# A change to a kernel

A Trainium2 kernel in raw Bass. Each change is traced through the code before it is run; then its result is given, and at the end why.

## The inputs

From the reference program:

~~~python
D_MODEL = 1024
BATCH = 1
SEQ = 512
DEPTH = 2
CTX_LEN = 256
GRID_W = 64
N_MIXERS = 3
EXPAND = 2
D_INNER = EXPAND * D_MODEL
EPS = 1e-6
DIFF_DH = 64
DIFF_VDH = 2 * DIFF_DH
DIFF_HEADS = D_INNER // DIFF_VDH
ATTN_QBLOCK = 128
ROPE_THETA = 10000.0
NA_DH = 64
NA_HEADS = D_INNER // NA_DH
NA_WIN_H = 8
NA_WIN_W = 16
NA_QCB = NA_WIN_W
NA_BAND = 2 * NA_WIN_W
NA_NCB = GRID_W // NA_QCB
MLSTM_HEADS = 4
MLSTM_DH = D_INNER // MLSTM_HEADS
MLSTM_CONV = 4
MLSTM_CONV_PAD = (2, 1)
QKV_BLOCK = 4
QKV_NBLK = D_INNER // QKV_BLOCK
MLSTM_CHUNK = 64
F32 = jnp.float32
CHUNK = 64
N_META = 16
PAD = 2 * CHUNK - N_META
LEAD = PAD + N_META
Q_BLOCK = 128
N_A_LAYERS = DEPTH // 2
N_B_LAYERS = DEPTH - N_A_LAYERS
NEG = -1e30
DN_HEADS = D_MODEL // 128
DN_DK = 128
DN_DV = 128
DN_KW = DN_HEADS * DN_DK
DN_VW = DN_HEADS * DN_DV
CONV_K = 4
MLA_HEADS = D_MODEL // 128
QK_NOPE = 128
QK_ROPE = 64
QK_DIM = QK_NOPE + QK_ROPE
V_HEAD = 128
MLA_VW = MLA_HEADS * V_HEAD
KV_RANK = D_MODEL // 4
def setup_inputs(seed=0):
    out = dict(first_inputs(seed))
    for name, value in second_inputs(seed + 1).items():
        if name != "x":
            out[name + "_2"] = value
    return out
def setup_inputs(seed=0):
    import zlib
    import numpy as np
    out = dict(_drawn_inputs(seed))
    spreads = {}
    factors = {'mod_b': 2.733,
     'norm_g': 8.0,
     'a_qn_g': 8.0,
     'a_kn_g': 8.0,
     'a_lam': 8.0,
     'a_subln_g': 8.0,
     'b_qn_g': 8.0,
     'b_kn_g': 8.0,
     'b_rpb': 8.0,
     'a_norm_2': 6.797,
     'a_o_gain_2': 8.0,
     'kv_norm_2': 8.0,
     'kv_latent_norm_2': 8.0,
     'k_gain_2': 8.0,
     'b_norm_2': 8.0,
     'b_q_latent_norm_2': 8.0,
     'b_q_gain_2': 8.0}
    for name, (base, spread) in spreads.items():
        noise = np.random.default_rng([zlib.crc32(name.encode()), seed]).standard_normal(out[name].shape)
        drawn = base * np.exp(spread * noise) if base else spread * noise
        out[name] = jnp.asarray(drawn.astype(out[name].dtype))
    for name, factor in factors.items():
        out[name] = (out[name] * factor).astype(out[name].dtype)
    return out
~~~

## The kernel

This version passes the check below. Parts that the changes do not touch are left out, as marked.

~~~python
from contextlib import ExitStack
import numpy as np
import concourse.bass as bass
from concourse import mybir
F32 = mybir.dt.float32
BF16 = mybir.dt.bfloat16
ALU = mybir.AluOpType
ACT = mybir.ActivationFunctionType
AX_X = mybir.AxisListType.X
P = 128
D = 1024
KD = D // P
# ... lines 13 to 284 left out
class DiffMixer:
# ... lines 286 to 387 left out
    def tensor(self, pe):
        nc, s = self.nc, self.s
        def project(x, a0, a1):
            b, t = x // NT, x % NT
            if a0 == 0:
                if t == 0:
                    pe.wait_ge(self.w_loaded[b % 2], 16 * (b // 2 + 1))
                if x >= 2:
                    pe.wait_ge(self.evac, x - 1)
            w = s.w[:, b % 2, :].rearrange("p (a n) -> p a n", a=KD)
            for a in range(a0, a1):
                ins = nc.tensor.matmul(s.psP[:, x % 2, :], s.uT[:, a, t * P:(t + 1) * P], w[:, a, :],
                                       start=(a == 0), stop=(a == KD - 1))
            if a1 == KD:
                ins.then_inc(self.done, 1)
# ... lines 403 to 485 left out
        for i, x, y in self.turns():
            if i == 0:
                pe.wait_ge(opening.late_rows, len(opening.late_place))
            if i is not None:
                scores(i)
            if x is not None:
                opening.tensor_before(pe, x)
                project(x, 0, 6)
            if y is not None:
                out_part(y, 0, 6)
            if i is not None:
# ... lines 497 to 499 left out
            if x is not None:
                project(x, 6, KD)
                opening.tensor_after(pe, x)
            if y is not None:
                out_part(y, 6, KD)
            if i is not None:
# ... lines 506 to 513 left out
    def scalar(self, act):
# ... lines 515 to 557 left out
        for i, x, y in self.turns():
# ... lines 559 to 565 left out
            if last is not None:
                squares(last)
            if i is not None:
                exponentials(i)
            if x is not None and x >= 2:
                copy_heads(x - 2)
            if i is not None:
# ... lines 573 to 618 left out
    def vector(self, dve):
# ... lines 620 to 651 left out
        def evacuate(x):
# ... lines 653 to 657 left out
            elif kind == "z":
# ... lines 659 to 714 left out
        for i, x, y in self.turns():
# ... lines 716 to 719 left out
            if i is None:
                opening.late_vector(dve, x)
            last = self.STEPS - 1 if y == 0 else (x - 1 if x else None)
            heads = last is not None and self.step(last)[1] in "kq"
            if i is not None:
# ... lines 725 to 727 left out
            if i is not None:
                weights(i)
            if last is not None:
# ... lines 731 to 1040 left out
class NearMixer:
# ... lines 1042 to 1147 left out
    def load(self, sp, b, n):
# ... lines 1149 to 1152 left out
        elif b:
# ... lines 1154 to 1205 left out
    def tensor(self, pe, order, table_out):
        nc, s, norm, H = self.nc, self.s, self.norm, self.H
        def project(m):
            j, a = divmod(m, 4)
            x, p = j // 7, self.ORDER[j % 7]
            g, kind, pr = self.step(x)
            b, first, _ = self.chunk(x)
            if a == 0:
                if j >= 4:
                    pe.wait_ge(self.parts, self.read(j - 4))
                if first and p in (1, 2, 3):
                    pe.wait_ge(self.w_in_sem[p - 1], 16 * (b + 1))
                if first and p in (6, 7, 4):
                    pe.wait_ge(self.ts, 4 * b + {6: 2, 7: 3, 4: 4}[p])
                if b == 0:
                    if p == 1:
                        pe.wait_ge(norm.dve_done, 2 * pr + 1)
                    elif p == 2:
                        pe.wait_ge(norm.act_done, 2 * pr + 1)
                    elif p in (6, 3, 7):
                        pe.wait_ge(norm.sums, 4 * pr + {6: 2, 3: 3, 7: 4}[p])
                    elif p == 4:
                        pe.wait_ge(norm.act_done, 2 * pr + 2)
            if p in (1, 2, 4, 7):
                k, t = {1: (a, 0), 2: (4 + a, 0), 4: (4 + a, 1), 7: (a, 1)}[p]
                tokens = s.uT[:, k, :].rearrange("p (i t n) -> p i t n", t=2, n=P)[:, :, t, :]
            else:
                tokens = s.us[:, {5: 0, 6: 1, 3: 2}[p], a, :, :]
            if p in (1, 2, 3, 7):
                k, c = {1: (a, 0), 2: (4 + a, 0), 3: (4 + a, 1), 7: (a, 1)}[p]
                w = s.w[:, k, H * c:H * (c + 1)]
            else:
                w = s.wt[:, {5: 0, 6: 1, 4: 2}[p], a, :]
            if kind == "z":
                lhsT, rhs = w[:, pr * P:(pr + 1) * P], tokens[:, 0:2, :]
                out = s.psP[:, j % 4, 0:H].rearrange("p (i n) -> p i n", n=P)
            else:
                lhsT, rhs, out = tokens[:, pr, :], w, s.psP[:, j % 4, 0:H]
            ins = nc.tensor.matmul(out, lhsT, rhs, start=(a == 0), stop=(a == 3))
            if a == 3:
                ins.then_inc(self.done, 1)
# ... lines 1247 to 1261 left out
        def products(m0, m1):
            for m in range(m0, m1):
                if m < self.PRODUCTS:
                    project(m)
# ... lines 1266 to 1438 left out
    def weight_sum(self, dve, b, n):
# ... lines 1440 to 1447 left out
        elif n == 2:
# ... lines 1449 to 1451 left out
        elif n == 3:
# ... lines 1453 to 1472 left out
    def add_part(self, dve, j):
# ... lines 1474 to 1488 left out
        elif p == 2:
            dve.wait_ge(self.parts, n + 1)
            nc.vector.tensor_tensor(c11, part, ps, ALU.add).then_inc(self.parts, 1)
        elif p == 6:
            nc.vector.tensor_tensor(part, part, ps, ALU.add).then_inc(self.parts, 1)
        elif p == 5:
            dve.wait_ge(self.parts, n + 3)
            nc.vector.tensor_tensor(c22, part, ps, ALU.add).then_inc(self.parts, 1)
        elif p == 3:
            dve.wait_ge(self.parts, n + 4)
            nc.vector.tensor_tensor(c12, c22, ps, ALU.add).then_inc(self.parts, 1)
        elif p == 7:
# ... lines 1501 to 1505 left out
    def add_parts(self, dve, i, early):
        for j in (self.early if early else self.late)[i]:
# ... lines 1508 to 1513 left out
            elif first and p in (2, 6):
# ... lines 1515 to 1520 left out
            elif n:
# ... lines 1522 to 1845 left out
                ins = nc.vector.tensor_scalar(s.uT[:, b, chunk_cols(t)], self.place(t, b), self.gcol[:, b:b + 1], None, ALU.mult)
            ve.done(ins, "uT%d" % t)
        normed(0)
        for t in range(1, CH):
            normed(t)
            evacuate(t - 1)
        evacuate(LT)
        dve.wait_ge(te.sem, te.at("taps"))
        ve.done(nc.vector.tensor_copy(s.cw[:, :, :, :].rearrange("p c h k -> p (c h k)"), s.ps[:, 4, 0:96]), "cw")
        dve.wait_ge(self.const_in, 16 * self.N_CONST)
        chain.mark(nc.vector.tensor_scalar(self.gain, self.gain, 0.5, None, ALU.mult))
        chain.mark(nc.vector.tensor_copy(s.neg[:, :], self.neg))
    def gates_T(self, pe):
        nc, s, ac, te = self.nc, self.s, self.ac, self.te
        pe.wait_ge(ac.sem, ac.at("gates"))
        pe.wait_ge(self.ve.sem, self.ve.at("memsets"))
        for t in range(CH):
            ins = nc.tensor.transpose(s.ps[0:chunk_len(t), 7, t * 16:(t + 1) * 16], self.gates[:, chunk_cols(t)],
                                      s.ident[0:16, 0:16])
        te.done(ins, "gates_T")
    def vector_gates(self, dve):
        nc, s, te, ac, ve, row, chain = self.nc, self.s, self.te, self.ac, self.ve, self.row, self.chain
        dve.wait_ge(te.sem, te.at("gates_T"))
        ve.done(nc.vector.tensor_tensor(row(TMP), self.ba_ps[:, 1], self.dtb.unsqueeze(2).to_broadcast([P, NH, CH]), ALU.add), "x")
        dve.wait_ge(ve.sem, ve.at("x"))
        chain.step(nc.vector.tensor_scalar(row(G), row(TMP), -1.0, None, ALU.mult))
        ve.done(nc.vector.tensor_tensor(row(G), row(G), row(TMP), ALU.min), "absx")
        dve.wait_ge(ac.sem, ac.at("exp_alog"))
        ve.done(nc.vector.tensor_scalar(row(G), row(G), 1.0, None, ALU.add), "onep")
        dve.wait_ge(ac.sem, ac.at("ln"))
        chain.step(nc.vector.scalar_tensor_tensor(row(G), row(TMP), 0.0, row(G), ALU.max, ALU.add))
        ve.done(nc.vector.scalar_tensor_tensor(row(G), row(G), -1.0, self.alog.unsqueeze(2).to_broadcast([P, NH, CH]),
                                               ALU.mult, ALU.mult), "gmul")
        dve.wait_ge(ve.sem, ve.at("gmul"))
        ve.done(nc.vector.tensor_scalar(s.sm[:, G, :, 0], s.sm[:, G, :, 0], self.valid, None, ALU.mult), "g")
        ve.done(nc.vector.tensor_scalar(row(BETA), row(BETA), 0.5, 0.5, ALU.mult, ALU.add), "beta")
    def scalar_gates(self, act):
        nc, ve, row = self.nc, self.ve, self.row
        ac = self.ac
        act.wait_ge(ve.sem, ve.at("x"))
        ac.done(nc.scalar.activation(row(BETA), self.ba_ps[:, 0], ACT.Tanh, scale=0.5), "beta_tanh")
        act.wait_ge(ve.sem, ve.at("absx"))
        ac.done(nc.scalar.activation(row(G), row(G), ACT.Exp), "exp_x")
        act.wait_ge(self.const_in, 16 * self.N_CONST)
        ac.done(nc.scalar.activation(self.alog, self.alog, ACT.Exp), "exp_alog")
        act.wait_ge(ve.sem, ve.at("onep"))
        ac.done(nc.scalar.activation(row(G), row(G), ACT.Ln), "ln")
    def gate_sums(self, pe):
        nc, s, ac, ve, te = self.nc, self.s, self.ac, self.ve, self.te
        pe.wait_ge(ve.sem, ve.at("g"))
        g = self.row(G).rearrange("p h t -> p (h t)")
        nc.tensor.matmul(s.ps[:, 6, 0:NH * CH], s.masks[:, 0, :], g, start=True, stop=True)
        te.done(nc.tensor.matmul(s.ps[:, 6, NH * CH:2 * NH * CH], s.masks[:, LEVELS + 1, :], g, start=True, stop=True), "sums")
    def vector_decays(self, dve):
        nc, s, te, ac, ve, row, chain = self.nc, self.s, self.te, self.ac, self.ve, self.row, self.chain
        dve.wait_ge(te.sem, te.at("sums"))
        ve.done(nc.vector.tensor_copy(row(GC), self.sums_ps[:, 0]), "gc")
        dve.wait_ge(ve.sem, ve.at("gc"))
        ve.done(nc.vector.tensor_tensor(row(GL), self.sums_ps[:, 1], row(GC), ALU.subtract), "gdec")
        dve.wait_ge(ac.sem, ac.at("egl"))
        chain.mark(nc.vector.memset(row(QUARTER), 0.25))
        chain.mark(nc.vector.tensor_scalar(row(NBETA), row(BETA), -1.0, None, ALU.mult))
        chain.mark(nc.vector.tensor_scalar(row(NGC), row(GC), -1.0, None, ALU.mult))
        chain.mark(nc.vector.tensor_scalar(row(EG), row(EG), 0.5, None, ALU.mult))
        chain.mark(nc.vector.memset(s.ps[:, 6, 0:2 * CH], 0.0))
        chain.settle()
        ve.done(nc.vector.tensor_scalar(row(EDEC), row(EDEC), 0.5, None, ALU.mult), "facs")
    def scalar_decays(self, act):
        nc, ve, row = self.nc, self.ve, self.row
        ac = self.ac
        act.wait_ge(ve.sem, ve.at("gdec"))
        ac.done(nc.scalar.activation(row(EG), row(GC), ACT.Exp), "eg")
        ac.done(nc.scalar.activation(row(EDEC), row(GL), ACT.Exp), "edec")
        ac.done(nc.scalar.activation(row(EGL), self.sums_ps[:, 1], ACT.Exp), "egl")
    def gates_done(self, pe):
        pe.wait_ge(self.ve.sem, self.ve.at("facs"))
def load_head(sp, dst, w, h, w_in):
    for i in range(4):
        cols = slice((h + i * NH) * P, (h + i * NH + 1) * P)
        sp.dma_start(dst[:, :, i, :], w[:, cols].rearrange("(a p) n -> p a n", p=P)).then_inc(w_in[h % 2], 16)
# ... lines 1926 to 1931 stand in the diff
    def __init__(self, nc, sem, s, a, h2, h3, w_in, prepare):
        self.nc, self.s, self.a, self.h2, self.h3, self.w_in = nc, s, a, h2, h3, w_in
        self.prepare = prepare
        names = ("z", "z_copied", "conv", "conv_tanh", "silu", "gate_tanh", "gated_z")
        (self.z, self.zc, self.cn, self.ct, self.si, self.gt, self.gz) = (sem("dh_" + n) for n in names)
        names = ("squares", "square_sums", "sums_eps", "rstd", "factors", "log_decays", "decays", "kk",
                 "system", "kq", "attention", "keys_T", "keys_scaled", "values_T", "values_scaled", "first_level",
                 "first_inverse_T", "first_inverse", "first_copied")
        (self.sq, self.sm, self.se, self.rs, self.fa, self.gr, self.dm, self.kk, self.lt, self.kq, self.at,
         self.tk, self.kd, self.tv, self.vb, self.b1, self.x1, self.x1T, self.x1c) = (sem("df_" + n) for n in names)
        names = ("level", "bx", "bx_copied", "x", "xT", "x_subtracted", "xT_subtracted", "u0", "u0_scaled", "wT",
                 "wT_copied")
        (self.bt, self.bx, self.bc, self.xx, self.xt, self.xs, self.xts, self.u0, self.u0s, self.wd,
         self.wdc) = (sem("ds_" + n) for n in names)
        names = ("state_products", "u", "outputs", "state", "outputs_copied", "squares", "rstd_order", "rstd", "scaled",
                 "scaled_T", "gated")
        (self.ws, self.us, self.oo, self.st, self.oc, self.os, self.cr, self.cs, self.y, self.yT,
         self.fin) = (sem("dc_" + n) for n in names)
        self.wo_in, self.pm, self.pa, self.stored = (sem("do_" + n) for n in ("w_in", "part", "added", "stored"))
        self.parts = [(n, t, 0, NH - 2) for t in range(1, CH) for n in range(2)]
        self.rest = [(n, 0, 0, NH) for n in range(2)] + [(n, t, NH - 2, NH) for t in range(1, CH) for n in range(2)]
        self.OPEN = 7
        self.begun = [(k, e) for e in range(NH - 1) for k in range(2)] + [(k, NH - 2) for k in range(2, self.OPEN)]
        self.main = slice(N_META, TOK)
        self.first = slice(0, N_META)
    def turns(self):
        return range(-2, NH + 1)
    def heads(self, i):
        return [h if 0 <= h < NH else None for h in (i, i + 1, i + 2, i - 1)]
    def part_at(self, i, g):
        q = {1: 0, 3: 1, 4: 2, 5: 3, 7: 4, 9: 5, 10: 6, 11: 7}
        return q.get(g) if i == NH - 1 else None
    def level(self, g):
        return 2 + g // 2
    def out_bank(self, q):
        k = q - len(self.parts)
        return 4 + q % 3 if k < 0 else k % self.OPEN
    def chunks(self, l):
        return range(int(2 ** (l - 1) >= N_META), CH)
    def place(self, main, first, t):
        ps = self.s.ps
        return ps[0:N_META, first[0], first[1]:first[1] + N_META] if t == 0 else ps[:, main, (t - 1) * P:t * P]
    def sync(self, sp):
        s, w = self.s, self.a["a_w_in_2"][0]
        for h in range(2, NH):
            sp.wait_ge(self.z, 8 * (h - 1))
            load_head(sp, s.w[h % 2], w, h, self.w_in)
        w_out = self.a["a_w_out_2"][0].rearrange("(h p) n -> p h n", p=P)
        for n in range(2):
            sp.wait_ge(self.z, 8 * (NH - 1 + n))
            sp.dma_start(s.wo[n], w_out[:, :, n * BANK:(n + 1) * BANK]).then_inc(self.wo_in, 16)
        for k, (n, t, _, _) in enumerate(self.rest):
            sp.wait_ge(self.pa, len(self.parts) + k + 1)
            cols, r = slice(n * BANK, (n + 1) * BANK), chunk_cols(t)
            sp.dma_start(self.h3[r, cols], s.rows[0:chunk_len(t), t, cols]).then_inc(self.stored, 16)
# ... lines 1987 to 1997 stand in the diff
                    pe.wait_ge(self.zc, 6 * h0 + x0 + 1)
# ... lines 1999 to 2008 stand in the diff
            pe.wait_ge(self.sq, 2 * h + 2)
            if h:
                pe.wait_ge(self.x1c, h)
            if h >= 2:
                pe.wait_ge(self.u0s, h - 1)
            for r in range(2):
                for t in range(CH):
                    ins = nc.tensor.matmul(ps[0:chunk_len(t), 6, r * CH + t:r * CH + t + 1], s.sq[:, r, chunk_cols(t)],
                                           s.masks[:, LEVELS + 1, 0:1], start=True, stop=True)
            ins.then_inc(self.sm, 1)
        def log_decays(h):
            pe.wait_ge(self.se, h + 1)
            for t in range(CH):
                n = chunk_len(t)
                out = self.place(5, (6, P), t)
                nc.tensor.matmul(out, s.ident16[0:n, 0:n], s.neg[0:n, 0:n], start=True, stop=False)
                ins = nc.tensor.matmul(out, s.sm[0:n, G, h, t:t + 1].to_broadcast([n, n]), s.masks[0:n, 0, 0:n],
                                       start=False, stop=True)
            ins.then_inc(self.gr, 1)
        def key_products(h):
            pe.wait_ge(self.dm, h + 1)
            for t in range(CH):
                k = s.ck[:, h % 2, chunk_cols(t)]
                ins = nc.tensor.matmul(self.place(5, (6, P), t), k, k, start=True, stop=True)
            ins.then_inc(self.kk, 1)
        def query_products(h):
            pe.wait_ge(self.lt, h + 1)
            for t in range(CH):
                ins = nc.tensor.matmul(self.place(5, (6, P), t), s.ck[:, h % 2, chunk_cols(t)], s.cq[:, h % 4, chunk_cols(t)],
                                       start=True, stop=True)
            ins.then_inc(self.kq, 1)
        def token_rows(src, done):
            for t in range(CH):
                n = chunk_len(t)
                out = ps[0:N_META, 6, P:2 * P] if t == 0 else ps[:, 5, (t - 1) * P:t * P]
                ins = nc.tensor.transpose(out, src[:, chunk_cols(t)], s.ident[:, :])
            ins.then_inc(done, 1)
        def keys_T(h):
            pe.wait_ge(self.at, h + 1)
            token_rows(s.ck[:, h % 2, :], self.tk)
        def values_T(h):
            pe.wait_ge(self.kd, h + 1)
            pe.wait_ge(self.si, 3 * h + 3)
            token_rows(s.cv[:, h % 2, :], self.tv)
        def first_inverse(h):
            pe.wait_ge(self.vb, h + 1)
            pe.wait_ge(self.x1, h + 1)
            for t in range(CH):
                n = chunk_len(t)
                ins = nc.tensor.transpose(self.place(5, (6, P), t), s.XT[0:n, h % 2, chunk_cols(t)], s.ident[0:n, 0:n])
            ins.then_inc(self.x1T, 1)
        fold = {0: sums, 1: log_decays, 2: key_products, 4: query_products, 6: keys_T, 8: values_T, 10: first_inverse}
        def level_products(h, l):
            pe.wait_ge(self.bt, 6 * h + l - 1)
            if l == 2:
                pe.wait_ge(self.x1c, h + 1)
                if h:
                    pe.wait_ge(self.xts, 6 * h)
            else:
                pe.wait_ge(self.xs, 5 * h + l - 2)
                pe.wait_ge(self.xts, 6 * h + l - 2)
            for t in self.chunks(l):
                n, cols = chunk_len(t), chunk_cols(t)
                ins = nc.tensor.matmul(self.place(0, (3, 0), t), s.BT[0:n, cols], s.X[0:n, h % 2, cols], start=True, stop=True)
            ins.then_inc(self.bx, 1)
        def inverse_products(h, l):
            pe.wait_ge(self.bc, 6 * h + l - 1)
            if l == 2 and h:
                pe.wait_ge(self.wdc, h)
                pe.wait_ge(self.u0s, h)
            def x_product(t):
                n, cols = chunk_len(t), chunk_cols(t)
                return nc.tensor.matmul(self.place(1, (3, 16), t), s.XT[0:n, h % 2, cols], s.BX[0:n, cols],
                                        start=True, stop=True)
            def xT_product(t):
                n, cols = chunk_len(t), chunk_cols(t)
                return nc.tensor.matmul(self.place(2, (3, 32), t), s.BX[0:n, cols], s.XT[0:n, h % 2, cols],
                                        start=True, stop=True)
            if self.chunks(l)[0] == 0:
                x_product(0)
# ... lines 2089 to 2108 left out
                ins = nc.tensor.matmul(ps[:, 1, (t - 1) * P:t * P], s.kbe[:, h % 2, (t - 1) * P:t * P],
                                       s.XT[:, h % 2, chunk_cols(t)], start=True, stop=True)
            ins.then_inc(self.wd, 1)
        def scan(h, kind, t):
            n, j = chunk_len(t), CH * h + t
            rows = slice(0, n)
            if kind == "w":
                pe.wait_ge(self.oc, j)
                if t == 1:
                    pe.wait_ge(self.wdc, h + 1)
                nc.tensor.matmul(ps[:, 7, 0:P], s.wdT[:, (t - 1) * P:t * P], s.state[:, :], start=True, stop=True
                                 ).then_inc(self.ws, 1)
                return
            if t == 0:
                pe.wait_ge(self.u0s, h + 1)
                if h:
                    pe.wait_ge(self.fin, CH * h)
                u = s.u0[0:n, 0:P]
            else:
                pe.wait_ge(self.us, LT * h + t)
                if t >= 2:
                    pe.wait_ge(self.fin, CH * h + t - 1)
                u = s.u[:, t % 2, :]
                nc.tensor.matmul(ps[:, 7, P:2 * P], s.cq[:, h % 4, chunk_cols(t)], s.state[:, :], start=True, stop=True)
            if t < LT:
                nc.tensor.matmul(ps[:, 7, 2 * P:3 * P], s.kd[rows, h % 3, t * P:(t + 1) * P], u, start=True, stop=True)
            nc.tensor.matmul(ps[rows, 7, 0:P], s.attT[rows, h % 3, chunk_cols(t)], u, start=True, stop=True
                             ).then_inc(self.oo, 1)
        def gated_T(h, t):
            n, j = chunk_len(t), CH * h + t
            pe.wait_ge(self.y, j + 1)
            pe.wait_ge(self.oc, CH * h + min(t + 2, CH))
            if t == 4:
                pe.wait_ge(self.fin, j)
            nc.tensor.transpose(ps[:, 7, 3 * P:3 * P + n], s.y[0:n, t % 2, :], s.ident[0:n, 0:n]).then_inc(self.yT, 1)
        def begin_rest(j):
            k, e = self.begun[j]
            n, t, e0, _ = self.rest[k]
            if j == 0:
                pe.wait_ge(self.wdc, NH)
                pe.wait_ge(self.u0s, NH)
                pe.wait_ge(self.bc, 6 * NH)
                pe.wait_ge(self.xts, 6 * NH)
                pe.wait_ge(self.pa, len(self.parts))
            nc.tensor.matmul(ps[0:chunk_len(t), self.out_bank(len(self.parts) + k), :], s.yT[:, e, chunk_cols(t)],
                             s.wo[n][:, e, :], start=(e == e0), stop=False)
        def end_rest(k):
            n, t, e0, e1 = self.rest[k]
            if k >= self.OPEN:
                pe.wait_ge(self.pa, len(self.parts) + k - self.OPEN + 1)
            for e in range(e0 if k >= self.OPEN else e1 - 1, e1):
                ins = nc.tensor.matmul(ps[0:chunk_len(t), self.out_bank(len(self.parts) + k), :], s.yT[:, e, chunk_cols(t)],
                                       s.wo[n][:, e, :], start=(e == e0), stop=(e == e1 - 1))
            ins.then_inc(self.pm, 1)
        def out_products(k, n, t, e0, e1):
            b = self.out_bank(k)
            if k >= 3:
                pe.wait_ge(self.pa, k - 2)
            elif k == 0:
                pe.wait_ge(self.wo_in, 32)
                pe.wait_ge(self.gz, 2 * NH)
            else:
                pe.wait_ge(self.x1c, NH)
            m = chunk_len(t)
            for e in range(e0, e1):
                ins = nc.tensor.matmul(ps[0:m, b, :], s.yT[:, e, chunk_cols(t)], s.wo[n][:, e, :], start=(e == e0),
                                       stop=(e == e1 - 1))
            ins.then_inc(self.pm, 1)
        for i in self.turns():
            hs, hf, hp, hc = self.heads(i)
            for g in range(self.SLOTS):
                if hs is not None:
                    (inverse_products if g % 2 else level_products)(hs, self.level(g))
                if hc is not None:
                    if g in self.GATED_T:
                        gated_T(hc, self.GATED_T[g])
                    if g in self.SCAN:
                        scan(hc, *self.SCAN[g])
                    if hc == NH - 1:
                        for j in range(2 * g, min(2 * g + 2, len(self.begun))):
# ... lines 2189 to 2195 stand in the diff
                    if hp == 0 and self.PIECE[g] == 3:
                        self.prepare.gate_sums(pe)
                q = self.part_at(i, g)
                if q is not None:
                    out_products(q, *self.parts[q])
            if hs is not None:
                solved_products(hs)
        pe.wait_ge(self.fin, CH * NH)
        for k in range(len(self.rest)):
            end_rest(k)
    def scalar(self, act):
        nc, s = self.nc, self.s
        ps = s.ps
        half = TOK // 2
        def copy_piece(h, x):
            i, part = divmod(x, 2)
            act.wait_ge(self.z, 8 * h + x + 1)
            if i < 3:
                if h:
                    act.wait_ge(self.cn, 12 * (h - 1) + 4 * (i + 1))
                nc.scalar.copy(s.zp[:, i, 3 + part * half:3 + (part + 1) * half], ps[:, 4, 0:half]).then_inc(self.zc, 1)
            else:
                if h:
                    act.wait_ge(self.gz, 2 * (h - 1) + part + 1)
                nc.scalar.activation(s.thg[:, part * half:(part + 1) * half], ps[:, 4, 0:half], ACT.Tanh, scale=0.5
                                     ).then_inc(self.gt, 1)
        def tanh(h, i):
            act.wait_ge(self.cn, 12 * h + 4 * (i + 1))
            if 3 * h + i:
                act.wait_ge(self.si, 3 * h + i)
            nc.scalar.activation(s.th[:, :], s.ct[:, (3 * h + i) % 2, :], ACT.Tanh, scale=0.5).then_inc(self.ct, 1)
        def squares(h, r):
            act.wait_ge(self.si, 3 * h + r + 1)
            if h:
                act.wait_ge(self.sm, h)
            x = s.cq[:, h % 4, :] if r == 0 else s.ck[:, h % 2, :]
            nc.scalar.activation(s.sq[:, r, :], x, ACT.Square, scale=0.5).then_inc(self.sq, 1)
        def decays(h):
            act.wait_ge(self.gr, h + 1)
            if h:
                act.wait_ge(self.at, h)
            for t in range(CH):
                n = chunk_len(t)
                ins = nc.scalar.activation(s.dm[0:n, chunk_cols(t)], self.place_of(t), ACT.Exp, bias=s.sm[0:n, NGC, h, t:t + 1])
            ins.then_inc(self.dm, 1)
        def copy_first(h):
            act.wait_ge(self.x1T, h + 1)
            if h >= 2:
                act.wait_ge(self.bx, 6 * (h - 1))
            nc.scalar.copy(s.X[0:N_META, h % 2, self.first], self.place_of(0))
            nc.scalar.copy(s.X[:, h % 2, self.main], ps[:, 5, :]).then_inc(self.x1c, 1)
        def copy_level(h, l):
            act.wait_ge(self.bx, 6 * h + l - 1)
            if 6 * h + l > 2:
                act.wait_ge(self.xt, 6 * h + l - 2)
            if self.chunks(l)[0] == 0:
                nc.scalar.copy(s.BX[0:N_META, self.first], ps[0:N_META, 3, 0:N_META])
            nc.scalar.copy(s.BX[:, self.main], ps[:, 0, :]).then_inc(self.bc, 1)
        def copy_wT(h):
            act.wait_ge(self.wd, h + 1)
            if h:
                act.wait_ge(self.ws, LT * h)
            nc.scalar.copy(s.wdT[:, :], ps[:, 1, :]).then_inc(self.wdc, 1)
        def out_squares(h, t):
            n, j = chunk_len(t), CH * h + t
            act.wait_ge(self.oc, j + 1)
            if j:
                act.wait_ge(self.os, j)
            if j >= 2:
                act.wait_ge(self.cs, j - 1)
            nc.scalar.activation(s.dump[0:n], s.o[0:n, t % 2, :], ACT.Square, scale=s.fac[0:n, h % 4, FS_ROW, t:t + 1],
                                 accum_out=s.tiny[0:n, 64 + j % 2:65 + j % 2]).then_inc(self.os, 1)
        for i in self.turns():
            hs, hf, hp, hc = self.heads(i)
            for g in range(self.SLOTS):
                if hs is not None and g % 2 == 0:
                    copy_level(hs, self.level(g))
                if hc is not None and g in self.SCAN and self.SCAN[g][0] == "o":
                    out_squares(hc, self.SCAN[g][1])
                if hf is not None:
                    if g == 1:
                        decays(hf)
# ... lines 2278 to 2289 stand in the diff
                        squares(hp, g - 8)
            if hs is not None:
                copy_wT(hs)
    def place_of(self, t):
        return self.place(5, (6, P), t)
    def gpsimd(self, pool):
        nc, s = self.nc, self.s
        def rstd(h):
            rs = s.tiny[:, 10:20]
            pool.wait_ge(self.se, h + 1)
            if h:
                pool.wait_ge(self.fa, 5 * h)
            nc.gpsimd.tensor_tensor(rs, s.tiny[:, 0:10], s.half[:, :], ALU.pow).then_inc(self.rs, 1)
        def out_rstd(h, t):
            n, j = chunk_len(t), CH * h + t
            x = s.tiny[0:n, 68 + j % 2:69 + j % 2]
            pool.wait_ge(self.os, j + 1)
            if j >= 2:
                pool.wait_ge(self.y, j - 1)
            nc.gpsimd.tensor_tensor(x, s.tiny[0:n, 64 + j % 2:65 + j % 2], s.eps[0:n, 0:1], ALU.add).then_inc(self.cr, 1)
            pool.wait_ge(self.cr, 2 * j + 1)
            nc.gpsimd.tensor_tensor(x, x, s.half[0:n, 0:1], ALU.pow).then_inc(self.cr, 1)
            pool.wait_ge(self.cr, 2 * j + 2)
            nc.gpsimd.tensor_tensor(x, x, s.fac[0:n, h % 4, FQ_ROW, t:t + 1], ALU.mult).then_inc(self.cs, 1)
        for i in self.turns():
            hs, hf, hp, hc = self.heads(i)
            for g in range(self.SLOTS):
                if hc is not None and g in self.SCAN and self.SCAN[g][0] == "o":
                    out_rstd(hc, self.SCAN[g][1])
                if hf is not None and g == 0:
                    rstd(hf)
    def vector(self, dve):
        nc, s = self.nc, self.s
        ps = s.ps
        half = TOK // 2
        main, first = self.main, self.first
        by_chunk = lambda x: x.rearrange("p (t d) -> p t d", d=P)
        mask = lambda l: s.masks[:, l:l + 1, :].to_broadcast([P, LT, P])
        def conv(h, i, k):
            out = s.ct[:, (3 * h + i) % 2, :]
            j = 12 * h + 4 * i + 3 - k
            if k == 3:
                dve.wait_ge(self.zc, 6 * h + 2 * i + 2)
                if 3 * h + i >= 2:
                    dve.wait_ge(self.si, 3 * h + i - 1)
                nc.vector.tensor_scalar(out, s.zp[:, i, 3:3 + TOK], s.cw[:, i, h, 3:4], None, ALU.mult).then_inc(self.cn, 1)
            else:
                dve.wait_ge(self.cn, j)
                nc.vector.scalar_tensor_tensor(out, s.zp[:, i, k:k + TOK], s.cw[:, i, h, k:k + 1], out, ALU.mult,
                                               ALU.add).then_inc(self.cn, 1)
        def silu(h, i):
            out = (s.cq[:, h % 4, :], s.ck[:, h % 2, :], s.cv[:, h % 2, :])[i]
            dve.wait_ge(self.ct, 3 * h + i + 1)
            if i == 0 and h >= 4:
                dve.wait_ge(self.oo, CH * (h - 3))
            if i == 1 and h >= 2:
                dve.wait_ge(self.tk, h - 1)
            if i == 2 and h >= 2:
                dve.wait_ge(self.tv, h - 1)
            nc.vector.scalar_tensor_tensor(out, s.th[:, :], 1.0, s.ct[:, (3 * h + i) % 2, :], ALU.add, ALU.mult
                                           ).then_inc(self.si, 1)
        def gate(h, part):
            dve.wait_ge(self.gt, 2 * h + part + 1)
            cols = slice(part * half, (part + 1) * half)
            nc.vector.scalar_tensor_tensor(s.yT[:, h, cols], s.thg[:, cols], 1.0, ps[:, 4, 0:half], ALU.add, ALU.mult
                                           ).then_inc(self.gz, 1)
        def sums(h):
            dve.wait_ge(self.sm, h + 1)
            if h:
                dve.wait_ge(self.rs, h)
                dve.wait_ge(self.fa, 5 * h)
            nc.vector.tensor_scalar(s.tiny[:, 0:10], ps[:, 6, 0:10], EPS, None, ALU.add).then_inc(self.se, 1)
        def factors(h):
            f = s.fac[:, h % 4, :, :]
            rq, rk, k2 = s.tiny[:, 10:15], s.tiny[:, 15:20], s.tiny[:, 5:10]
            dve.wait_ge(self.rs, h + 1)
            if h >= 4:
                dve.wait_ge(self.y, CH * (h - 3))
                dve.wait_ge(self.cs, CH * (h - 3))
            nc.vector.tensor_tensor(f[:, 0:4, :], s.sm[:, 0:4, h, :], rk.unsqueeze(1).to_broadcast([P, 4, CH]), ALU.mult
# ... lines 2370 to 2387 left out
        def first_level(h):
            dve.wait_ge(self.lt, h + 1)
            nc.vector.tensor_tensor(s.B1[0:N_META, first], s.LT[0:N_META, h % 2, first], s.masks[0:N_META, 1, 0:N_META], ALU.mult)
            nc.vector.tensor_tensor(by_chunk(s.B1[:, main]), by_chunk(s.LT[:, h % 2, main]), mask(1), ALU.mult
                                    ).then_inc(self.b1, 1)
        def first_inverse(h):
            dve.wait_ge(self.b1, h + 1)
# ... lines 2395 to 2490 left out
        for i in self.turns():
            hs, hf, hp, hc = self.heads(i)
            for g in range(self.SLOTS):
                if hp is not None and g == self.SLOTS - 1:
                    gate(hp, 0)
                if hs is not None:
                    if g % 2:
                        inverse(hs, self.level(g))
                    elif g < self.SLOTS - 2:
                        level(hs, self.level(g) + 1)
                if hc is not None:
# ... lines 2502 to 2507 left out
                if hf is not None:
# ... lines 2509 to 2516 left out
                if hp == 0 and g == 3:
                    self.prepare.vector_gates(dve)
                if hp == 0 and g == 7:
                    self.prepare.vector_decays(dve)
                if hp is not None:
                    for at, x in ((4, 0), (6, 1), (10, 2)):
                        if g in (at, at + 1):
                            for k in (3, 2) if g == at else (1, 0):
                                conv(hp, x, k)
                    if g in (6, 8):
                        silu(hp, (g - 6) // 2)
                q = self.part_at(i, g)
                if q is not None:
                    out_add(q, *self.parts[q][0:2])
            if hf is not None:
                level(hf, 2)
            if hs is not None:
# ... lines 2534 to 2536 left out
def delta_layer(nc, sem, s, a, h2, h3, w_in, ahead):
    prepare = DeltaPrepare(nc, sem, s, a, h2, w_in, ahead)
    mixer = DeltaMixer(nc, sem, s, a, h2, h3, w_in, prepare)
    with nc.Block() as block:
        @block.sync
        def _(sp):
            prepare.sync(sp)
            mixer.sync(sp)
        @block.tensor
        def _(pe):
            prepare.tensor(pe)
            mixer.tensor(pe)
        @block.scalar
        def _(act):
            prepare.scalar(act)
            mixer.scalar(act)
        @block.gpsimd
        def _(pool):
            prepare.gpsimd(pool)
            mixer.gpsimd(pool)
        @block.vector
        def _(dve):
            prepare.vector(dve)
# ... lines 2560 to 2628 left out
class LatentMixer:
# ... lines 2630 to 2695 left out
    def gate_products(self, pe, i):
# ... lines 2697 to 2701 left out
        elif i == 6:
            pe.wait_ge(ve.sem, ve.at("qpT%d" % (LT - 1)))
        elif i == 7:
# ... lines 2705 to 3119 left out
class LatentAttention:
# ... lines 3121 to 3153 left out
    def tensor(self, pe):
# ... lines 3155 to 3157 left out
        def scores(u):
            h, t = units[u]
            if self.prior[u] is not None:
# ... lines 3161 to 3192 left out
        def project(i, h):
            n, t = self.out_tiles[i]
            if h == 0:
                if t == 0:
                    pe.wait_ge(self.mixer.wo_in[n], 16)
                if i >= 4:
                    pe.wait_ge(self.added, i - 3)
            if i < 2 and h >= NH - 2:
                pe.wait_ge(self.y_done, h + 1)
            ins = nc.tensor.matmul(s.ps[:, (i + 1) % 4, :], self.yT[:, h, t * P:(t + 1) * P], s.wo[n][:, h, :],
                                   start=(h == 0), stop=(h == NH - 1))
            if h == NH - 1:
                ins.then_inc(self.mm, 1)
# ... lines 3206 to 3217 left out
        for h in range(NH - 1):
            project(0, h)
        for piece in range(4):
            values(NH - 1, piece)
        for h in range(NH - 1):
            project(1, h)
        project(0, NH - 1)
        project(1, NH - 1)
        for i in range(2, len(self.out_tiles)):
            for h in range(NH):
                project(i, h)
# ... lines 3229 to 3346 left out
def program(nc, a, upto=4):
    with ExitStack() as top:
# ... lines 3349 to 3351 left out
        h2 = a.get("h2") or nc.dram_tensor("h2", (N_LAT, D), F32, kind="Internal").ap()
# ... lines 3353 to 3408 left out
~~~

## The check

Each version is built for the chip and then run in the instruction-level simulator with its race detector on. The run must end, and the outputs must be finite and agree with the reference within bounds. A version can fail by a data race, a semaphore race, a deadlock, NaN or inf, wrong values, a read of memory that it has not written, or a refusal by the build. The simulator fills memory that was never written with NaN and refuses most reads of bytes that still belong to an earlier tile.

## Change 1, to the kernel above

~~~diff
--- before.py
+++ after.py
@@ -1926,6 +1926,7 @@
 class DeltaMixer:
     SLOTS = 2 * (LEVELS - 1)
     PIECE = {1: 0, 3: 1, 4: 2, 5: 3, 7: 4, 9: 5, 10: 6, 11: 7}
+    SPLIT = 7
     SCAN = {0: ("o", 0), 1: ("w", 1), 2: ("o", 1), 3: ("w", 2), 4: ("o", 2), 5: ("w", 3), 6: ("o", 3), 7: ("w", 4),
             8: ("o", 4)}
     GATED_T = {3: 0, 5: 1, 7: 2, 9: 3, 10: 4}
@@ -1987,11 +1988,11 @@
     def tensor(self, pe):
         nc, s = self.nc, self.s
         ps = s.ps
-        def project(h, x):
+        def project(h, x, b0=0, b1=KD):
             i, half = divmod(x, 2)
             if x == 0:
                 pe.wait_ge(self.w_in[h % 2], 64 * (h // 2 + 1))
-            if 8 * h + x:
+            if b0 == 0 and 8 * h + x:
                 before = 8 * h + x - 1
                 h0, x0 = divmod(before, 8)
                 if x0 < 6:
@@ -1999,10 +2000,11 @@
                 else:
                     pe.wait_ge(self.gz, 2 * h0 + x0 - 5)
             n = TOK // 2
-            for b in range(KD):
+            for b in range(b0, b1):
                 ins = nc.tensor.matmul(ps[:, 4, 0:n], s.w[h % 2][:, b, i, :], s.uT[:, b, half * n:(half + 1) * n],
                                        start=(b == 0), stop=(b == KD - 1))
-            ins.then_inc(self.z, 1)
+            if b1 == KD:
+                ins.then_inc(self.z, 1)
         def sums(h):
             if h == 0:
                 self.prepare.gates_done(pe)
@@ -2189,7 +2191,11 @@
                             begin_rest(j)
                 if hf is not None and g in fold:
                     fold[g](hf)
-                if hp is not None and g in self.PIECE:
+                if hp is not None and g == self.SPLIT:
+                    project(hp, self.PIECE[g], 0, KD // 2)
+                elif hp is not None and g == self.SPLIT + 1:
+                    project(hp, self.PIECE[g - 1], KD // 2, KD)
+                elif hp is not None and g in self.PIECE:
                     project(hp, self.PIECE[g])
                     if hp == 0 and self.PIECE[g] == 0:
                         self.prepare.gates_T(pe)
@@ -2278,12 +2284,14 @@
                     if g == 10:
                         copy_first(hf)
                 if hp is not None:
-                    if g in self.PIECE:
+                    if g == self.SPLIT + 1:
+                        copy_piece(hp, self.PIECE[g - 1])
+                    elif g in self.PIECE and g != self.SPLIT:
                         copy_piece(hp, self.PIECE[g])
                         if hp == 0 and self.PIECE[g] == 2:
                             self.prepare.scalar_gates(act)
-                        if hp == 0 and self.PIECE[g] == 4:
-                            self.prepare.scalar_decays(act)
+                    if hp == 0 and g == self.SPLIT + 1:
+                        self.prepare.scalar_decays(act)
                     if g in (5, 7, 11):
                         tanh(hp, (5, 7, 11).index(g))
                     if g in (8, 9):
~~~

### Trace

1. The diff, hunk by hunk.
   - Hunk 1 adds the constant `SPLIT = 7` to `DeltaMixer`. `PIECE[7]` is 4.
   - Hunk 2 gives `project(h, x, b0=0, b1=KD)` a range. The guard on the bank-reuse wait becomes `b0 == 0 and 8 * h + x`. It touches PSUM bank 4 and the waits on `zc` and `gz`.
   - Hunk 3 makes the matmul loop run `range(b0, b1)`, and `z` is incremented only when `b1 == KD`.
   - Hunk 4, tensor turns: slot 7 runs piece 4 with b 0..3, slot 8 runs b 4..7, and other slots are as before.
   - Hunk 5, scalar turns: `copy_piece(hp, 4)` moves from slot 7 to slot 8, and `scalar_decays` moves from slot 7 to slot 8 for `hp == 0`. The activation outputs `row(EG)`, `row(EDEC)`, `row(EGL)` and the semaphore behind `ac` are unchanged in content.

2. The accumulation across the two halves. Piece 4 gives i = 2, half = 0. The first call issues b = 0..3 into `ps[:, 4, 0:n]` with `start=(b == 0)`. The second issues b = 4..7, with `stop` at 7. Does another TensorE write reach bank 4 in between? At slot 8 the queue may hold `level_products` (banks 0 and 3), `gated_T` and `scan` (bank 7), and `values_T` (banks 5 and 6). `out_products` uses banks 4 to 6, but only at i = NH-1, where `hp` = NH+1 is None. `begin_rest` runs with `hc == NH - 1`, so i = NH, where `hp` is None too. The Trainium skill's PSUM page says a `first_mm` clears bits only in its own bank and quadrants, so the open group in bank 4 keeps its partial sum.

3. The wait counts on bank 4. For h = 0, piece 4: before = 3, so the wait is `zc >= 4`, made in the first half. The second half makes none, and nothing reads or writes bank 4 in between, because `z` has not moved. After the second half `z` = 5, and `copy_piece(0, 4)` waits `z >= 8*0+4+1` = 5. Piece 5 at slot 9 waits `zc >= 5`, which the copy at slot 8 raises. The counts of `z` remain one per piece, eight per head, so `sync`'s `8 * (h - 1)` still holds. This closes.

4. The branch structure on TensorE. `gates_T` stays at piece 0 (slot 1), and `gate_sums` at piece 3 (slot 5). Neither is at slot 7 or 8, so both still execute.

5. Scalar side, first turn i = -2. `heads(-2)` gives hs None, hf None, hp = 0, hc None. ScalarE therefore issues only the `hp` work:
   - slot 1: copy 0; slot 3: copy 1; slot 4: copy 2, then `scalar_gates`;
   - slot 5: copy 3, then `tanh(0, 0)`;
   - slot 7: no copy now, and `tanh(0, 1)` from `if g in (5, 7, 11)`;
   - slot 8: copy 4, `scalar_decays`, `squares(0, 0)`.
   
   Before the change slot 7 was copy 4, `scalar_decays`, then `tanh(0, 1)`. The relative order of `scalar_decays` and `tanh(0, 1)` has turned round. Can `tanh(0, 1)` complete before `scalar_decays`?

6. What `tanh(0, 1)` waits for: `act.wait_ge(self.cn, 12 * h + 4 * (i + 1))` with h = 0, i = 1, which is `cn >= 8`. The printed increments of `cn` are all in `conv` on VectorE, one per call.

7. VectorE, same turn. The slots run `for at, x in ((4, 0), (6, 1), (10, 2))`:
   - slot 3: `vector_gates`;
   - slot 4: conv 0 with k = 3, 2, `cn` = 2; slot 5: k = 1, 0, `cn` = 4;
   - slot 6: conv 1 with k = 3, 2, `cn` = 6, then `silu(0, 0)`, which waits `ct >= 1`, given by `tanh(0, 0)` at ScalarE slot 5;
   - slot 7: `if hp == 0 and g == 7: self.prepare.vector_decays(dve)` stands ahead of the `conv` loop, and only then k = 1, 0, which would bring `cn` to 8.

8. What `vector_decays` needs. It waits for `te` "sums" (TensorE slot 5, independent of ScalarE's slot 7), writes `gc`, then `gdec`, and then issues `dve.wait_ge(ac.sem, ac.at("egl"))`. The mark "egl" is made by the last line of `scalar_decays`. That call now sits at ScalarE slot 8, after `tanh(0, 1)` in the same stream.

9. The cycle with numbers. ScalarE stands at `cn >= 8` with `cn` = 6. VectorE stands at "egl" with the two remaining `conv(0, 1, ...)` calls behind it in its program. ScalarE cannot issue `scalar_decays` before its wait passes, and VectorE cannot issue the convs before its own. Could another increment lift either semaphore? The `cn` updates belong to `conv`, and the next ones are the blocked pair. The mark class behind `ac.at` is not printed, but "egl" follows "eg" and "edec" in one function, and nothing ahead of `scalar_decays` bears that name. No later ScalarE mark can come first either, since ScalarE is stopped.

10. Does TensorE break it? It finishes slot 7's half and slot 8's half of piece 4 (`zc >= 4` was met at slot 5), then stops at slot 9 on `zc >= 5`. Its work raises neither `cn` nor the "egl" mark. GpSimd's mixer work at this turn has hf and hc None, so it adds nothing.

11. Remaining places. For hp >= 1 there is no `scalar_decays` or `vector_decays`. `tanh(h, 1)` needs conv 1 alone, whose input piece 3 is copied at slot 5. `conv(h, 2)` at slot 10 waits `zc >= 6h+6`, given at slot 9. Those turns would order correctly if reached.

12. Weighing. The split accumulation and its counts close. The moved `scalar_decays` forms a two-engine cycle in the very first turn, on every schedule: ScalarE waits for `cn` = 8 and VectorE for "egl". No output work of this layer gets past it, so the forecast is a deadlock at slot 7 of turn -2.

Verdict before the run: it deadlocks (chance of passing: 3 in 100).

### Result

The version deadlocked.

~~~text
DeadlockException: Deadlock detected!
simulate(): machine quiescent with 50 timeline(s) still parked — deadlock:
  core 0 I-16031: parked on SemWait { wait: SyncWait { sync_type: semaphore, id: 119, ant_name: Some("dh_z"), wait_mode: sem_ge_imm, wait_value: Some(8), wait_reg: None }, receive_overhead_ns: 0 }
  core 0 I-16237: parked on SemWait { wait: SyncWait { sync_type: semaphore, id: 120, ant_name: Some("dh_z_copied"), wait_mode: sem_ge_imm, wait_value: Some(5), wait_reg: None }, receive_overhead_ns: 29 }
  core 0 I-18665: parked on SemWait { wait: SyncWait { sync_type: semaphore, id: 121, ant_name: Some("dh_conv"), wait_mode: sem_ge_imm, wait_value: Some(8), wait_reg: None }, receive_overhead_ns: 4 }
[cut]
~~~

## Trying a fix

Step 9 found this cycle. In the message, `dh_conv` 8 is the wait of `tanh(0, 1)`, `dh_z_copied` 5 is piece 5's wait on TensorE (step 10), and `dh_z` 8 is `sync`'s wait for head 2. VectorE's wait for "egl" is not in the part shown.

~~~diff
--- before.py
+++ after.py
@@ -2291,5 +2291,5 @@
                         if hp == 0 and self.PIECE[g] == 2:
                             self.prepare.scalar_gates(act)
-                    if hp == 0 and g == self.SPLIT + 1:
+                    if hp == 0 and g == self.SPLIT:
                         self.prepare.scalar_decays(act)
                     if g in (5, 7, 11):
~~~

`scalar_decays` again precedes `tanh(0, 1)` at slot 7. It waits only for "gdec", which needs the sums of TensorE's slot 5, so "egl" arrives and `cn` reaches 8. The split and the copy of piece 4 at slot 8 stay. The remaining risk is a left-out line that relied on the earlier wait for `z`; the printed waits of slots 8 and 9 all run forward, so a pass is likely. Chance of passing: 92 in 100.

The patched version passed the check.

The pass confirms that calling `scalar_decays` in slot 7 breaks the cycle, and that the split product and piece 4's copy at slot 8 stand beside it; the patched version was not run on a chip. The patch cures the fault. It gives up one line of the change, the delayed `scalar_decays`, and adds no wait. By the printed code, calling `vector_decays` behind the `conv` loop of VectorE's slot 7 would break the cycle too, since `cn` would reach 8 before the wait for "egl"; that was not run.

## Why change 1 failed

The rule comes from the code: each engine issues its stream in order, so a call must not stand behind a wait that another engine can meet only after that call's own mark. Before the change, `if hp == 0 and self.PIECE[g] == 4:` put `scalar_decays` in slot 7, ahead of the `tanh`.

A chip would hang too: the debugging page of the Trainium skill lists unsatisfiable semaphore waits as a cause of hangs. Not run.

The trace in hindsight. The forecast was right, and steps 5 to 9 decided it. Some details are off and change nothing. Step 2 lists `gated_T` at slot 8, but `GATED_T` has no entry 8. It also gives `level_products` banks 0 and 3 there, but slot 8 is level 6, where `chunks` leaves out chunk 0, so only bank 0 is written. Step 11 says `tanh(h, 1)` needs conv 1 alone, but it also waits on `si`. Step 6 leaves out the same wait for `tanh(0, 1)`, `si` >= 1, which `silu(0, 0)` meets at slot 6. Step 9 rests on the unprinted class behind `ac.at`, as it says. The pass of the patched version, which keeps the split accumulation in bank 4, agrees with steps 2 and 3 in the simulator; it was not run on a chip.

To carry over. When a call is moved by a slot in one engine's stream, list the waits it now stands behind, and check whether any of them can be met only after the moved call's mark, directly or through the waits of other engines.
